# A change to a kernel

A Trainium2 kernel in raw Bass. Each change is traced through the code before it is run; then its result is given, and at the end why.

## The inputs

From the reference program:

~~~python
D_MODEL = 1024
BATCH = 1
SEQ = 128
DEPTH = 1
DEC_BATCH = 1
DEC_SEQ = 512
PAST_LEN = 128
GRID_W = 64
HEAD_DIM = 64
N_Q_HEADS = 8
N_KV_HEADS = 2
GROUP = N_Q_HEADS // N_KV_HEADS
ATTN_WIDTH = N_Q_HEADS * HEAD_DIM
KV_WIDTH = N_KV_HEADS * HEAD_DIM
RG_WIDTH = D_MODEL - ATTN_WIDTH
RG_BLOCKS = 8
RG_BLOCK = RG_WIDTH // RG_BLOCKS
CONV_W = 4
C_LRU = 8.0
N_EXPERTS = 16
CAP_FACTOR = 2
D_EXPERT = 1024
Q_BLOCK = 128
ROPE_THETA = 10000.0
NORM_EPS = 1e-6
ALPHA = (2.0 * DEPTH) ** 0.25
BETA = (8.0 * DEPTH) ** -0.25
IN_WIDTH = ATTN_WIDTH + 2 * KV_WIDTH + 2 * RG_WIDTH
kernel_name = "hybrid_gqa_rglru_ec_moe_diffusion_step"
_drawn_inputs = setup_inputs
def setup_inputs(seed: int = 0) -> dict:
    key = jax.random.key(seed)
    ks = jax.random.split(key, 32)
    nrm = lambda k, s, sc: jax.random.normal(k, s, jnp.float32) * sc
    D = D_MODEL
    u = jax.random.uniform(ks[15], (DEPTH, 2, RG_WIDTH), jnp.float32, 0.9, 0.999)
    s = u ** (1.0 / C_LRU)
    rg_lambda = jnp.log(s) - jnp.log1p(-s)
    return {
        'x_prompt': nrm(ks[0], (BATCH, SEQ, D), 1.0),
        'x_sample': nrm(ks[1], (DEC_BATCH, DEC_SEQ, D), 1.0),
        'cache_k': nrm(ks[2], (DEC_BATCH, DEPTH, PAST_LEN, N_KV_HEADS, HEAD_DIM), 1.0),
        'cache_v': nrm(ks[3], (DEC_BATCH, DEPTH, PAST_LEN, N_KV_HEADS, HEAD_DIM), 1.0),
        'state_h': nrm(ks[4], (DEC_BATCH, DEPTH, 2, RG_WIDTH), 0.5),
        'c': nrm(ks[5], (DEC_BATCH, D), 1.0),
        'c_ctx': nrm(ks[6], (D,), 1.0),
        'w_mod': nrm(ks[7], (DEPTH, D, 6 * D), D ** -0.5),
        'b_mod': nrm(ks[8], (DEPTH, 6 * D), 0.02),
        'w_in': nrm(ks[9], (DEPTH, D, IN_WIDTH), D ** -0.5),
        'q_norm_g': 1.0 + nrm(ks[10], (DEPTH, HEAD_DIM), 0.02),
        'k_norm_g': 1.0 + nrm(ks[11], (DEPTH, HEAD_DIM), 0.02),
        'conv_w': nrm(ks[12], (DEPTH, CONV_W, RG_WIDTH), CONV_W ** -0.5),
        'conv_b': nrm(ks[13], (DEPTH, RG_WIDTH), 0.02),
        'w_rg_a': nrm(ks[14], (DEPTH, 2, RG_BLOCKS, RG_BLOCK, RG_BLOCK), RG_BLOCK ** -0.5),
        'b_rg_a': nrm(ks[16], (DEPTH, 2, RG_WIDTH), 0.02),
        'w_rg_x': nrm(ks[17], (DEPTH, 2, RG_BLOCKS, RG_BLOCK, RG_BLOCK), RG_BLOCK ** -0.5),
        'b_rg_x': nrm(ks[18], (DEPTH, 2, RG_WIDTH), 0.02),
        'rg_lambda': rg_lambda,
        'w_out': nrm(ks[19], (DEPTH, D, D), BETA * D ** -0.5),
        'ln1_g': 1.0 + nrm(ks[20], (DEPTH, D), 0.02),
        'ln1_b': nrm(ks[21], (DEPTH, D), 0.02),
        'w_router': nrm(ks[22], (DEPTH, D, N_EXPERTS), D ** -0.5),
        'w_gate_up': nrm(ks[23], (DEPTH, N_EXPERTS, D, 2 * D_EXPERT), D ** -0.5),
        'w_down': nrm(ks[24], (DEPTH, N_EXPERTS, D_EXPERT, D), BETA * D_EXPERT ** -0.5),
        'ln2_g': 1.0 + nrm(ks[25], (DEPTH, D), 0.02),
        'ln2_b': nrm(ks[26], (DEPTH, D), 0.02),
    }
def setup_inputs(seed=0):
    import zlib
    import numpy as np
    out = dict(_drawn_inputs(seed))
    spreads = {}
    factors = {'cache_k': 7.295,
     'cache_v': 7.531,
     'q_norm_g': 8.0,
     'k_norm_g': 7.863,
     'b_rg_a': 21.993,
     'b_rg_x': 6.879,
     'ln2_b': 2.803}
    for name, (base, spread) in spreads.items():
        noise = np.random.default_rng([zlib.crc32(name.encode()), seed]).standard_normal(out[name].shape)
        drawn = base * np.exp(spread * noise) if base else spread * noise
        out[name] = __import__('jax').numpy.asarray(drawn.astype(out[name].dtype))
    for name, factor in factors.items():
        out[name] = (out[name] * factor).astype(out[name].dtype)
    return out
~~~

## The kernel

This version passes the check below. Parts that the changes do not touch are left out, as marked.

~~~python
from contextlib import ExitStack
import numpy as np
import concourse.bass as bass
from concourse import mybir
F32 = mybir.dt.float32
F32R = mybir.dt.float32r
U32 = mybir.dt.uint32
ALU = mybir.AluOpType
ACT = mybir.ActivationFunctionType
AX = mybir.AxisListType
P = 128
D = 1024
# ... lines 13 to 18 stand in the diff
HD, NQ, NKV = 64, 8, 2
QW, KVW = NQ * HD, NKV * HD
QKV = QW + 2 * KVW
RG = 512
RJ = RG // P
NE, CAP_S, CAP_P = 16, 64, 16
SL = CAP_S + CAP_P
# ... lines 26 to 28 left out
SCALE = HD ** -0.5
C_LRU = 8.0
MG = 33
GRID_W = 64
RING = 8
WR = 8
EB = 4
GU_PIECES = 8
E_PIECES = 3 * KC
# ... lines 38 to 45 stand in the diff
        _build(nc, ctx, t)
def _build(nc, ctx, t):
    def sem(name):
        return ctx.enter_context(nc.semaphore(name))
# ... lines 50 to 53 left out
    Dz = Cz + 20736
    Ez = Dz + 65536
    Fz = Ez + 40960
    assert Fz + 40960 <= nc.sbuf_usable_end
    small = [base]
    def at(name, shape, off, dt=F32):
        return nc.alloc_sbuf_tensor_at(name, shape, dt, offset=off)
# ... lines 61 to 71 left out
    iota_tok = consts[:, P + 256:P + 256 + NT]
    cols = tile("cols", [P, R_END])
# ... lines 74 to 94 left out
    idx_slot = tile("idx_slot", [SL, NE + 1])
# ... lines 96 to 102 left out
    topf = tile("topf", [NE, SL])
    ring = at("ring", [P, RING, 1024], Bz)
    xt = at("xt", [P, CH, D], Cz)
    XRW = 648
    xr = at("xr", [P, RJ, XRW], Cz)
# ... lines 108 to 113 stand in the diff
    thx = [at("thx0", [P, RJ, NT], Dz + 2 * B10), at("thx1", [P, RJ, NT], Ez + 2 * B10)]
    hst = [at("hst0", [P, RJ, NT], Dz + 3 * B10), at("hst1", [P, RJ, NT], Dz + 4 * B10)]
    b_row = at("b_row", [MG, D], Dz + 5 * B10)
    m_row = [at("m_row0", [MG, D], Dz + 5 * B10 + 4096), at("m_row1", [MG, D], Dz + 5 * B10 + 8192)]
    Hh = at("Hh", [P, KC, NT], Ez, F32R)
    Hl = at("Hl", [P, KC, NT], Ez + 20480, F32R)
# ... lines 120 to 137 left out
    h2T = at("h2T", [P, KC, P], Fz + 8192)
    G1 = [at("G1s", [P, D], Fz + 12288), at("G1p", [P, D], Fz + 16384)]
    ln1g = at("ln1g", [P, D], Fz + 20480)
    ln1b = at("ln1b", [P, D], Fz + 24576)
# ... lines 142 to 147 stand in the diff
    G2 = at("G2", [SL, D], Fz + 32768)
    ysc = at("ysc", [SL, D], Fz + 36864)
    o = Dz
    Xh, Xl, Yh, Yl, ST = [], [], [], [], []
# ... lines 152 to 165 left out
    PS = ctx.enter_context(nc.psum_tensor("PS", [P, 4096], F32))
    def bank(b, lo=0, hi=512, rows=P):
        return PS[0:rows, 512 * b + lo:512 * b + hi]
    rt_w = t["w_router"][0].rearrange("(k p) e -> p k e", p=P)
    w_mod_v = t["w_mod"][0].rearrange("(k p) (g n) -> p k g n", p=P, n=D)
    w_in_v = t["w_in"][0].rearrange("(k p) n -> p k n", p=P)
# ... lines 172 to 174 left out
    mods_dram = nc.dram_tensor("mods_scratch", (4, 2, D), F32, kind="Internal").ap()
    h2_dram = nc.dram_tensor("h2_scratch", (NT, D), F32, kind="Internal").ap()
    y_s = t["y_sample"][0].rearrange("(c p) d -> p c d", p=P)
    x_s = t["x_sample"][0].rearrange("(c p) d -> p c d", p=P)
# ... lines 179 to 184 stand in the diff
    mod_used, mrow_ok, mrow_t, modT_ok = sem("mod_used"), sem("mrow_ok"), sem("mrow_t"), sem("modT_ok")
    var_ok, rstd_ok, xn_ok = sem("var_ok"), sem("rstd_ok"), sem("xn_ok")
    h_t, hmod_ok, h_lo = sem("h_t"), sem("hmod_ok"), sem("h_lo")
    split_hi, split_lo, wa_used = sem("split_hi"), sem("split_lo"), sem("wa_used")
    q_ps, q_free, sq_ok, v_ok, ss_ok, rs_ok = sem("q_ps"), sem("q_free"), sem("sq_ok"), sem("v_ok"), sem("ss_ok"), sem("rs_ok")
    qr_ok, qk_t, qk_ok = sem("qr_ok"), sem("qk_t"), sem("qk_ok")
# ... lines 191 to 197 stand in the diff
    s_ps, nmax_ok, exp_ok, prob_ok, pt_ps, pt_ok, pv_ps, cat_hi, cat_lo = (
        sem("s_ps"), sem("nmax_ok"), sem("exp_ok"), sem("prob_ok"), sem("pt_ps"), sem("pt_ok"), sem("pv_ps"),
        sem("cat_hi"), sem("cat_lo"))
    out_ps, out_free, g1_in, var2_ok, rstd2_ok, norm_ok, x1_ok, acc_ok = (
        sem("out_ps"), sem("out_free"), sem("g1_in"), sem("var2_ok"), sem("rstd2_ok"), sem("norm_ok"), sem("x1_ok"),
        sem("acc_ok"))
    mod2_in, sc2_in, h_ok, h_out = sem("mod2_in"), sem("sc2_in"), sem("h_ok"), [sem("h_out0"), sem("h_out1")]
    x2_t, h2_ok, lg_ps, lmax_ok, lexp_ok, aff_ok, aff_t = (sem("x2_t"), sem("h2_ok"), sem("lg_ps"), sem("lmax_ok"),
                                                           sem("lexp_ok"), sem("aff_ok"), sem("aff_t"))
    top_ok, top_t, slot_ok = sem("top_ok"), sem("top_t"), sem("slot_ok")
    idx_ready, tok_ready = sem("idx_ready"), sem("tok_ready")
    gathered, x_t = [sem("gathered0"), sem("gathered1")], sem("x_t")
    g2_in, pre_ok, W_hi, W_lo, W_used = sem("g2_in"), sem("pre_ok"), sem("W_hi"), sem("W_lo"), sem("W_used")
    X_hi, X_lo, act_ok, hrow_ok, ht_ps, ht_hi, ht_lo = (
        sem("X_hi"), sem("X_lo"), sem("act_ok"), sem("hrow_ok"), sem("ht_ps"), sem("ht_hi"), sem("ht_lo"))
    y_ok, y_hi, y_lo, cb_ps, cb_free = sem("y_ok"), sem("y_hi"), sem("y_lo"), sem("cb_ps"), sem("cb_free")
    last_ps, last_add = sem("last_ps"), sem("last_add")
    ln2_in, var3_ok, rstd3_ok, norm3_ok, y_out, pool_out = (
        sem("ln2_in"), sem("var3_ok"), sem("rstd3_ok"), sem("norm3_ok"), sem("y_out"), sem("pool_out"))
    stored = sem("stored")
# ... lines 218 to 224 stand in the diff
        bm_rows = t["b_mod"][0].rearrange("(r p) -> r p", p=P)
        for r0, src in ((R_C, t["c"][0].rearrange("(r p) -> r p", p=P)),
# ... lines 227 to 234 left out
            sp.dma_start(ring[r0:r0 + src.shape[0], 7, 0:P], src).then_inc(rows_in, 16)
            if r0 == R_C:
                sp.dma_start(consts[:], t["consts"]).then_inc(const_in, 16)
        def stream(u, dst, src):
            v = u - 4
            if u == 3:
                sp.wait_ge(rows_t, 1)
            if v >= U_O:
# ... lines 243 to 250 stand in the diff
        def slots(u, w=1024):
# ... lines 252 to 269 stand in the diff
                    src = w_gu_v[e][:, 2 * (unit % 4):2 * (unit % 4) + 2, m, unit // 4, :]
                    dst = ring[:, 2 * (unit % 4):2 * (unit % 4) + 2, 512 * m:512 * m + 512]
                else:
                    src = w_dn_v[e][:, 2 * (unit - 8) + m, :]
# ... lines 274 to 280 stand in the diff
                sp.wait_ge(W_lo, i * BODY_PIECES + (2 * m + 2))
                expert_dma((m + 4) % 12, EB * i + (m + 4) // 12)
        for m in range(12 * EB - 4):
            sp.wait_ge(W_lo, (NE // EB - 1) * BODY_PIECES + 2 * m + 2)
            expert_dma((m + 4) % 12, NE - EB + (m + 4) // 12)
        for c in range(CH):
            sp.wait_ge(y_out, c + 1)
            sp.dma_start(y_s[:, c, :] if c < PC else t["y_prompt"][0], xt[:, c, :]).then_inc(stored, 16)
        sp.wait_ge(stored, 16 * CH)
    @block.gpsimd
    def _(pool):
        seq = [0]
        def link(ins):
            seq[0] += 1
            ins.then_inc(pool_seq, 1)
            pool.wait_ge(pool_seq, seq[0])
# ... lines 297 to 317 left out
        for g, w in ((0, t["w_rg_a"]), (1, t["w_rg_x"])):
            for h in range(2):
                for d in range(2):
                    pool.dma_start(BD[64 * h:64 * h + 64, 8 * g + 4 * d:8 * g + 4 * d + 4, 64 * h:64 * h + 64],
# ... lines 322 to 328 stand in the diff
                pool.dma_start(b_row[row:row + 1, :], t["b_mod"][:, (m + 2) * D:(m + 3) * D]).then_inc(brow_in, 16)
            pool.wait_ge(mod_row, m + 1)
            for s, row in ((0, 0), (1, 32)):
                pool.dma_start(mods_dram[m, s:s + 1, :], m_row[m % 2][row:row + 1, :]).then_inc(row_out[m % 2], 16)
        pool.wait_ge(h_done, 2)
        for d, col in ((0, NT - 1), (1, N_S)):
# ... lines 335 to 348 stand in the diff
            pool.dma_start(dst[:], src.partition_broadcast(P)).then_inc(done, 16)
        def rstds(c, done):
            link(pow_mhalf(rstd[:, c:c + 1], mv[:, c, 1:2], 1, 1.0))
            pool.tensor_scalar(nmr[:, c:c + 1], mv[:, c, 0:1], rstd[:, c:c + 1], -1.0, ALU.mult, ALU.mult).then_inc(done, 1)
# ... lines 353 to 355 left out
        for c in range(CH):
            pool.wait_ge(var2_ok, 2 * c + 1)
            rstds(c, rstd2_ok)
            if c == PC:
                pool.dma_start(sc2[1][:], mods_dram[2, 1].partition_broadcast(P)).then_inc(sc2_in, 16)
            if c:
                h_store(c - 1)
# ... lines 363 to 372 stand in the diff
            pool.tensor_copy(idx_now[b][:], idx_u[:, e]).then_inc(idx_ready, 1)
            pool.wait_ge(idx_ready, count)
# ... lines 375 to 377 left out
        def y_parts(b, count, e1):
            pool.wait_ge(y_ok, count)
            pool.tensor_copy(tok_now[:], idx_slot[:, e1]).then_inc(tok_ready, 1)
            pool.wait_ge(tok_ready, count)
            wait_taker()
            pool.tensor_scalar(ST[b][:], iota_tok[0:SL, :], tok_now[:], None, ALU.is_equal)
            pool.wait_ge(y_hi, count)
# ... lines 385 to 390 stand in the diff
                    pool.wait_ge(x_t, 2 * EB * i + 2 * b)
                    gather((b + 1) % 2, bass.ds(EB * i + (b + 1), 1), EB * i + (b + 2))
                else:
# ... lines 394 to 400 stand in the diff
        for c in range(CH):
            pool.wait_ge(var3_ok, c + 1)
# ... lines 403 to 405 left out
    def pt_evac(act, u):
# ... lines 407 to 410 left out
        if c < PC:
            act.activation(PT[:, :, c * P:(c + 1) * P], PS[:, 2048:2048 + NT].rearrange("p (k n) -> p k n", k=5),
                           ACT.Copy).then_inc(pt_ok, 1)
        else:
            act.activation(PTp[:], PS[:, 2048:2048 + P], ACT.Copy).then_inc(pt_ok, 1)
    def cat_evac(act, j):
        act.wait_ge(pv_ps, 2 * j + 2)
# ... lines 418 to 423 stand in the diff
        act.wait_ge(nb_ok, 1)
        act.wait_ge(ct_zero, 1)
# ... lines 426 to 442 stand in the diff
            if k >= 2:
                act.wait_ge(h_lo, k - 1)
            act.activation(hmod[k % 2][:, 0:N_S], bank(4 + 2 * (k % 2)), ACT.Identity,
# ... lines 446 to 452 stand in the diff
            act.activation(qT[:, :, o:o + P], bank(4).rearrange("p (j n) -> p j n", j=4), ACT.Copy)
            o = c * P if c < PC else N_S + PAST
            act.activation(kT[:, :, o:o + P], bank(5, 0, 256).rearrange("p (j n) -> p j n", j=2), ACT.Copy).then_inc(qk_ok, 1)
# ... lines 456 to 462 stand in the diff
                act.wait_ge(ss_ok, c)
            act.activation(sq[:, 0:QW], bank(b), ACT.Square)
            act.activation(sq[:, QW:QW + KVW], bank(b + 1, 0, KVW), ACT.Square).then_inc(sq_ok, 1)
            act.activation(V[:, c if c < PC else 5, :], bank(b + 1, KVW, 2 * KVW), ACT.Copy).then_inc(v_ok, 1)
# ... lines 467 to 469 left out
        act.wait_ge(pads_ok, 1)
        for j in range(8):
# ... lines 472 to 508 stand in the diff
            act.wait_ge(nmax_ok, u + 1)
            if u >= 3:
                act.wait_ge(pt_ps, u - 2)
            act.activation(prob[u % 3][:, 0:w], PS[:, 1024 * (u % 2):1024 * (u % 2) + w], ACT.Exp,
                           bias=nmax[:, u % 2:u % 2 + 1], scale=SCALE, accum_out=ssum[:, u % 2:u % 2 + 1]).then_inc(exp_ok, 1)
            if u >= 1:
# ... lines 515 to 524 stand in the diff
            return act.activation(dst, src, ACT.Identity, bias=nmr[:, c:c + 1], scale=rstd[:, c:c + 1])
        def h2_evac(c):
# ... lines 527 to 559 left out
        with act.Fori(0, NE // EB) as i:
            for b in range(EB):
                for q in range(E_PIECES):
# ... lines 563 to 576 left out
                    if q in T_STEP:
                        h = T_STEP.index(q)
                        act.wait_ge(ht_ps, 2 * EB * i + (2 * b + h + 1))
                        act.activation(HTh[:, 4 * h:4 * h + 4, :], bank(6, 0, 4 * SL).rearrange("p (k s) -> p k s", k=4),
                                       ACT.Copy).then_inc(ht_hi, 1)
# ... lines 582 to 586 left out
    def _(pe):
        def three(out, w, x, first, last):
            pe.matmul(out, w[0], x[0], start=first, stop=False)
            pe.matmul(out, w[1], x[0], start=False, stop=False)
            return pe.matmul(out, w[0], x[1], start=False, stop=last)
        pe.wait_ge(rows_in, 16 * 9)
# ... lines 593 to 599 stand in the diff
                for half in range(2):
                    last = pe.matmul(bank(b + half, rows=MG), cT[:, k, :],
                                     ring[:, k, 512 * half:512 * half + 512], start=(k == 0), stop=(k == KC - 1))
                last.then_inc(mod_used, 1)
# ... lines 604 to 635 left out
        for c in range(CH):
# ... lines 637 to 649 left out
            last.then_inc(q_ps, 1)
            if c >= 2:
                qk_transposes(c - 2)
        for j in range(8):
# ... lines 654 to 657 left out
            else:
                pe.wait_ge(r_ok, j - 1)
            for k in range(KC):
# ... lines 661 to 668 stand in the diff
            if j == 1:
                qk_transposes(CH - 1)
                pe.wait_ge(qk_ok, CH)
# ... lines 672 to 677 left out
        for n in range(16):
            d, g, j = n // 8, (n // 4) % 2, n % 4
            b = 2 * ((n + 1) % 2)
            if n < 2:
                pe.wait_ge(r_ok, 7 + n)
            else:
# ... lines 684 to 699 stand in the diff
            rows = slice(64 * (h % 2), 64 * (h % 2) + 64)
            j, g, b = h // 2, h // (NQ // NKV), 2 * (u % 2)
            if u >= 2:
                pe.wait_ge(exp_ok, u - 1)
            if c < PC:
                q = qT[rows, j, c * P:(c + 1) * P]
                pe.matmul(bank(b), q, kT[rows, g, 0:N_S], start=True, stop=True)
                pe.matmul(bank(b + 1, 0, PAST), q, kT[rows, g, N_S:N_S + PAST], start=True, stop=True).then_inc(s_ps, 1)
            else:
                pe.matmul(bank(b, 0, N_P), qT[rows, j, N_S:NT], kT[rows, g, N_S + PAST:N_S + PAST + N_P],
                          start=True, stop=True).then_inc(s_ps, 1)
# ... lines 711 to 717 stand in the diff
            for k in range(5):
                pe.matmul(PS[r0:r0 + 64, 3072:3584], V[:, k, g * HD:(g + 1) * HD], PT[:, k, :],
                          start=(k == 0), stop=(k == 4))
            pe.matmul(PS[r0:r0 + 64, 3584:3584 + N_P], V[:, 5, g * HD:(g + 1) * HD], PTp[:],
# ... lines 722 to 746 left out
        def logits(c):
            pe.wait_ge(h2_ok, c + 1)
            for k in range(KC):
# ... lines 750 to 756 stand in the diff
            if c >= 2:
                pe.wait_ge(out_free, c - 1)
            for k in range(KC):
                if c == 0:
                    pe.wait_ge(split_lo, 16 + k + 1)
# ... lines 762 to 773 left out
        pe.wait_ge(aff_ok, 1)
        for c in range(CH):
# ... lines 776 to 781 stand in the diff
        def x_transposes(b, h, count):
            if h == 0:
# ... lines 784 to 792 left out
        for half in range(2):
            last = pe.matmul(bank(4 + half, rows=SL), ST[2][:, 0:SL], ST[2][:, 0:512], start=True, stop=True)
        last.then_inc(W_used, WR)
        def combine(out, n, pair):
            c, half = n // 2, n % 2
            for b in pair:
                lhs = ST[b][:, c * P:(c + 1) * P]
                pe.matmul(out, lhs, Yh[b][:, 512 * half:512 * half + 512], start=(b == pair[0]), stop=False)
                last = pe.matmul(out, lhs, Yl[b][:, 512 * half:512 * half + 512], start=False, stop=(b == pair[1]))
            return last
        with pe.Fori(0, NE // EB) as i:
            for b in range(EB):
                for q in range(E_PIECES):
# ... lines 806 to 842 left out
                    if r >= 0 and r % CB_EVERY == 0 and r // CB_EVERY < 10:
                        g = r // CB_EVERY
                        if g == 0:
# ... lines 846 to 859 stand in the diff
    def _(dve):
        seq = [0]
        def link(ins):
            seq[0] += 1
            ins.then_inc(dve_seq, 1)
            dve.wait_ge(dve_seq, seq[0])
# ... lines 866 to 890 left out
        dve.tensor_scalar(nsp[:, 0, :], acc, -1.0, None, ALU.mult).then_inc(nsp_ok, 1)
        dve.wait_ge(rstd_ok, 1)
        for c in range(CH):
            dve.tensor_scalar(xt[:, c, :], xt[:, c, :], mv[:, c, 0:1], rstd[:, c:c + 1],
                              ALU.subtract, ALU.mult).then_inc(xn_ok, 1)
        def mod_cols(g, b, w, plus):
            dve.wait_ge(mrow_t, g + 1)
            src = bank(b, 0, MG * KC).rearrange("p (k m) -> p k m", m=MG)
            for s_ in range(2):
# ... lines 900 to 916 stand in the diff
        dve.memset(xr[:, :, 646:648], 0.0).then_inc(pads_ok, 1)
# ... lines 918 to 921 left out
        for c in range(CH):
            b = 2 * (c % 2)
            dve.wait_ge(sq_ok, c + 1)
            dve.tensor_reduce(ssq[:, c % 2, :], heads(sq[:], 10), AX.X, ALU.add).then_inc(ss_ok, 1)
# ... lines 926 to 931 left out
            last = dve.tensor_tensor(heads(qn[:, QW:640], 2), heads(bank(b + 1, 0, KVW), 2),
# ... lines 933 to 935 left out
            dst = qn if c < PC else qr[c % 2]
# ... lines 937 to 942 left out
            if c < PC:
# ... lines 944 to 952 left out
                dve.tensor_tensor(t1, x1, cs(1), ALU.mult)
                link(dve.tensor_tensor(t2, x2, cs(0), ALU.mult))
                link(dve.tensor_tensor(y2, t1, t2, ALU.add))
            dve.tensor_copy(kd[c % 2][:].rearrange("p (g h d) -> p g h d", g=2, h=2),
# ... lines 957 to 963 stand in the diff
            dve.wait_ge(r_ok, j + 1)
            for o0, i0, w in ((0, 0, N_S), (N_S, 516, N_P)):
                def tap(m):
                    return xr[:, j, i0 + m:i0 + m + w]
# ... lines 968 to 970 left out
                for m in (1, 2):
                    link(dve.scalar_tensor_tensor(out, tap(m), cw[m], out, ALU.mult, ALU.add))
                last = dve.scalar_tensor_tensor(out, tap(3), cw[3], out, ALU.mult, ALU.add)
            last.then_inc(xc_ok, 1)
# ... lines 975 to 996 stand in the diff
                h0 = cols[:, R_H0 + 4 * d + j:R_H0 + 4 * d + j + 1]
                for o0, w, init in ((0, N_S, h0), (N_S, N_P, 0.0)):
                    a_, b_, h_ = (x_[:, j, o0:o0 + w] for x_ in (gate_r[d], gate_i[d], hst[d]))
                    if d:
                        a_, b_, h_ = a_[:, ::-1], b_[:, ::-1], h_[:, ::-1]
                    last = dve.tensor_tensor_scan(h_, a_, b_, init, ALU.mult, ALU.add)
# ... lines 1003 to 1013 stand in the diff
        for u in range(NQ * CH + 1):
            h, c = u // CH, u % CH
            if u < NQ * CH:
                w = NT if c < PC else N_P
# ... lines 1018 to 1021 left out
                dve.tensor_scalar(nmax[:, u % 2:u % 2 + 1], smax[:, u % 2:u % 2 + 1], -SCALE, None, ALU.mult).then_inc(nmax_ok, 1)
            if u:
                v = u - 1
                w = NT if v % CH < PC else N_P
                dve.wait_ge(exp_ok, u)
                link(dve.reciprocal(rsum[:, v % 2:v % 2 + 1], ssum[:, v % 2:v % 2 + 1]))
                dve.tensor_scalar(prob[v % 3][:, 0:w], prob[v % 3][:, 0:w], rsum[:, v % 2:v % 2 + 1], None,
# ... lines 1029 to 1039 stand in the diff
            dve.wait_ge(out_ps, c + 1)
            if c >= 2:
                dve.wait_ge(x2_t, c - 1)
                dve.wait_ge(h_out[c % 2], 16 * (c // 2))
            dve.tensor_tensor(h2[c % 2][:], PS[:, 1024 * (c % 2):1024 * (c % 2) + 1024], G1[0 if c < PC else 1][:],
                              ALU.mult).then_inc(out_free, 1)
            dve.wait_ge(x_again[c], 16)
            dve.wait_ge(out_free, c + 1)
# ... lines 1048 to 1092 left out
        dve.tensor_scalar(topf[:, CAP_S:SL], topi[:, CAP_S:SL], float(N_S), None, ALU.add).then_inc(top_ok, 1)
        dve.wait_ge(top_t, 1)
        dve.memset(idx_slot[:, 0:1], -1.0)
        dve.memset(g_slot[:, 0:1], 0.0)
        dve.tensor_copy(idx_u[:, 0:NE], bank(7, 0, NE, rows=SL))
# ... lines 1098 to 1103 stand in the diff
        def x_lo(b, h, count):
            dve.wait_ge(X_hi, count)
            dve.tensor_tensor(Xl[b][:, 4 * h:4 * h + 4, :], bank(6, 0, 4 * SL).rearrange("p (k s) -> p k s", k=4),
                              Xh[b][:, 4 * h:4 * h + 4, :].bitcast(F32), ALU.subtract).then_inc(X_lo, 1)
        def y_evac(count, e1, used):
            dve.wait_ge(W_used, used)
            dve.wait_ge(y_lo, count)
            dve.scalar_tensor_tensor(ysc[:], PS[0:SL, 2048:3072], g_slot[:, e1], G2[:], ALU.mult, ALU.mult).then_inc(y_ok, 1)
# ... lines 1112 to 1117 left out
        with dve.Fori(0, NE // EB) as i:
            for b in range(EB):
                for q in range(E_PIECES):
# ... lines 1121 to 1129 left out
                    if q in A_STEP:
                        h = A_STEP.index(q)
                        dve.wait_ge(act_ok, 2 * EB * i + (2 * b + h + 1))
                        dve.tensor_tensor(hrow[:], gate_act[:], bank(2 * h + 1, rows=SL), ALU.mult).then_inc(hrow_ok, 1)
                    if q in T_STEP:
                        h = T_STEP.index(q)
                        dve.wait_ge(ht_hi, 2 * EB * i + (2 * b + h + 1))
                        dve.tensor_tensor(HTl[:, 4 * h:4 * h + 4, :], bank(6, 0, 4 * SL).rearrange("p (k s) -> p k s", k=4),
                                          HTh[:, 4 * h:4 * h + 4, :].bitcast(F32), ALU.subtract).then_inc(ht_lo, 1)
                    p, r = n // 48, n % 48 - CB_START - CB_LAG
                    if r >= 0 and r % CB_EVERY == 0 and r // CB_EVERY < 10:
                        g = r // CB_EVERY
                        dve.wait_ge(cb_ps, 20 * i + (10 * p + g + 1))
# ... lines 1143 to 1148 stand in the diff
                b = 1024 * (c % 4)
                dve.wait_ge(last_ps, c + 1)
                dve.tensor_tensor(x, x, PS[:, b:b + 1024], ALU.add).then_inc(last_add, 1)
# ... lines 1152 to 1190 left out
~~~

## The check

Each version is built for the chip and then run in the instruction-level simulator with its race detector on. The run must end, and the outputs must be finite and agree with the reference within bounds. A version can fail by a data race, a semaphore race, a deadlock, NaN or inf, wrong values, a read of memory that it has not written, or a refusal by the build. The simulator fills memory that was never written with NaN and refuses most reads of bytes that still belong to an earlier tile.

## Change 1, to the kernel above

~~~diff
--- before.py
+++ after.py
@@ -13,6 +13,7 @@
 KC = D // P
 N_S, N_P = 512, 128
 NT = N_S + N_P
+HN = NT // 2
 CH = NT // P
 PC = CH - 1
 PAST = 128
@@ -38,8 +39,9 @@
 BODY_PIECES = EB * E_PIECES
 X_STEP, A_STEP, T_STEP, Y_STEP = (7, 11), (12, 20), (16, 22), 4
 PX_STEP, PT_STEP = (2, 6), (11, 18)
+RG_UNITS, W_UNITS = (5, 6, 7, 8), tuple(range(12, 36, 3))
 CB_START, CB_EVERY, CB_LAG = 7, 4, 4
-UNITS_A = (16 + 8 + 8 + 32 + 8) // 2
+UNITS_A = (16 + 8 + 24 + 8 + 8) // 2
 R_C, R_CTX, R_BM, R_CW, R_CB, R_BA, R_BX, R_LAM, R_H0, R_END = 0, 8, 16, 64, 80, 84, 92, 100, 108, 116
 def build(nc, t):
     with ExitStack() as ctx:
@@ -108,6 +110,7 @@
     gel = at("gel", [P, RJ, NT], Cz + 4 * RJ * XRW)
     WAh = at("WAh", [P, KC, 1024], Dz, F32R)
     WAl = at("WAl", [P, KC, 1024], Dz + 32768, F32R)
+    w_qkv = at("w_qkv", [P, KC, 1024], Dz + 32768)
     B10 = 4 * RJ * NT
     gate_r = [at("gate_r0", [P, RJ, NT], Dz), at("gate_r1", [P, RJ, NT], Ez)]
     gate_i = [at("gate_i0", [P, RJ, NT], Dz + B10), at("gate_i1", [P, RJ, NT], Ez + B10)]
@@ -142,6 +145,8 @@
     sc2 = [at("sc2s", [P, D], Fz + 28672), at("sc2p", [P, D], Fz + 12288)]
     sh2 = [at("sh2s", [P, D], Fz + 32768), at("sh2p", [P, D], Fz + 36864)]
     affw = at("affw", [NE, NT], Ez)
+    b5_row = at("b5_row", [MG, D], Fz + 36864)
+    m5_row = at("m5_row", [MG, D], Fz + 32768)
     Xg = [at("Xg0", [SL, D], Ez), at("Xg1", [SL, D], Ez + 4096)]
     Wl = at("Wl", [P, WR, 1024], Ez + 8192, F32R)
     Wh = at("Wh", [P, WR, 1024], Fz, F32R)
@@ -179,6 +184,7 @@
     rows_in, const_in, misc_in = sem("rows_in"), sem("const_in"), sem("misc_in")
     x_in = [sem(f"x_in{c}") for c in range(CH)]
     x_again = [sem(f"x_again{c}") for c in range(CH)]
+    w_qkv_in = [sem(f"w_qkv_in{m}") for m in range(4)]
     landed = [sem(f"landed{s}") for s in range(RING // 2)]
     cache_in = sem("cache_in")
     rows_t, ct_zero, ct_ok = sem("rows_t"), sem("ct_zero"), sem("ct_ok")
@@ -191,7 +197,7 @@
     r_ps, r_ok, pads_ok, xc_ok = sem("r_ps"), sem("r_ok"), sem("pads_ok"), sem("xc_ok")
     bd_zero, bd_in, g_ps, g_ok, th_ok, om_ok, sqr_ok = (sem("bd_zero"), sem("bd_in"), sem("g_ps"), sem("g_ok"), sem("th_ok"),
                                                          sem("om_ok"), sem("sqr_ok"))
-    rg_ok, h_done = sem("rg_ok"), sem("h_done")
+    rg_sum, rg_hi, rg_ok, h_done = sem("rg_sum"), sem("rg_hi"), sem("rg_ok"), sem("h_done")
     lam_e, nsp_ok, nb_ok = sem("lam_e"), sem("nsp_ok"), sem("nb_ok")
     brow_in, mod_row = sem("brow_in"), sem("mod_row")
     row_out = [sem("row_out0"), sem("row_out1")]
@@ -218,7 +224,7 @@
     dve_seq, pool_seq, hout = sem("dve_seq"), sem("pool_seq"), sem("hout")
     def landed_wait(eng, unit):
         eng.wait_ge(landed[unit % 4], 16 * (unit // 4 + 1))
-    U_Q, U_R, U_MB, U_O = 8, 12, 16, 32
+    U_R, U_MB, U_O, U_G = 8, 12, 24, 28
     block = ctx.enter_context(nc.Block())
     @block.sync
     def _(sp):
@@ -243,8 +249,8 @@
                 sp.wait_ge(split_lo, 16 + 2 * (v - U_O + 1))
             elif v >= U_MB:
                 sp.wait_ge(mod_used, 16 + 2 * (v - U_MB + 1))
-            elif v >= U_Q:
-                sp.wait_ge(split_lo, 2 * (v - U_Q + 1))
+            elif v >= U_R:
+                sp.wait_ge(split_lo, 8 + 2 * (v - U_R + 1))
             elif v >= 0:
                 sp.wait_ge(mod_used, 2 * (v + 1))
             sp.dma_start(dst, src).then_inc(landed[u % 4], 16)
@@ -252,18 +258,20 @@
             return ring[:, 2 * (u % 4):2 * (u % 4) + 2, 0:w]
         for u in range(8):
             stream(u, slots(u), w_mod_v[:, 2 * (u % 4):2 * (u % 4) + 2, u // 4, :])
-        for m in range(4):
-            stream(U_Q + m, slots(U_Q + m, QKV), w_in_v[:, 2 * m:2 * m + 2, 0:QKV])
-            if m == 0:
+            if u == 3:
+                for m in range(4):
+                    sp.dma_start(w_qkv[:, 2 * m:2 * m + 2, 0:QKV], w_in_v[:, 2 * m:2 * m + 2, 0:QKV]).then_inc(w_qkv_in[m], 16)
                 sp.dma_start(gqk[:, 0, :], t["q_norm_g"][0].partition_broadcast(P)).then_inc(misc_in, 16)
                 sp.dma_start(gqk[:, 1, :], t["k_norm_g"][0].partition_broadcast(P)).then_inc(misc_in, 16)
                 sp.dma_start(w_rt[:], rt_w).then_inc(misc_in, 16)
         for m in range(4):
             stream(U_R + m, slots(U_R + m), w_in_v[:, 2 * m:2 * m + 2, QKV:QKV + 2 * RG])
-        for m in range(16):
+        for m in range(12):
             stream(U_MB + m, slots(U_MB + m), w_mod_v[:, 2 * (m % 4):2 * (m % 4) + 2, 2 + m // 4, :])
         for m in range(4):
             stream(U_O + m, slots(U_O + m), w_out_v[:, 2 * m:2 * m + 2, :])
+        for m in range(4):
+            stream(U_G + m, slots(U_G + m), w_mod_v[:, 2 * m:2 * m + 2, 5, :])
         def expert_dma(unit, e):
             for m in range(2):
                 if unit < 8:
@@ -274,7 +282,7 @@
                     dst = ring[:, 2 * (unit % 4) + m, :]
                 sp.dma_start(dst, src).then_inc(landed[unit % 4], 16)
         for m in range(4):
-            sp.wait_ge(split_lo, 16 + 2 * (m + 1))
+            sp.wait_ge(mod_used, 40 + 2 * (m + 1))
             expert_dma(m, 0)
         with sp.Fori(0, NE // EB - 1) as i:
             for m in range(12 * EB):
@@ -322,7 +330,7 @@
                                    w[0, d, h::2].rearrange("j i o -> i j o")).then_inc(bd_in, 16)
         pool.wait_ge(r_ps, 8)
         link(pool.memset(b_row[:], 0.0))
-        for m in range(4):
+        for m in range(3):
             if m:
                 pool.wait_ge(mod_row, m)
             for row in (0, 32):
@@ -335,14 +343,17 @@
             pool.dma_start(t["new_h"][0, 0, d].rearrange("(j p) -> p j", p=P), hst_out[:, d, :],
                            allow_slow_non_contiguous=True
                            ).then_inc(hout, 16)
-        pool.wait_ge(rg_ok, 1)
+        link(pool.tensor_tensor(hst[0][:], hst[0][:], hst[1][:], ALU.add))
+        pool.wait_ge(r_ok, 8)
+        link(pool.tensor_tensor(hst[0][:], hst[0][:], gel[:], ALU.mult))
+        pool.memset(wait_scr[:], 0.0).then_inc(rg_sum, 1)
         for c in range(CH):
             src = x_s[:, c, :] if c < PC else t["x_prompt"][0]
             pool.dma_start(xt[:, c, :], src).then_inc(x_again[c], 16)
         pool.wait_ge(cat_lo, 4)
         pool.wait_ge(cat_hi, 4)
         pool.wait_ge(row_out[0], 64)
-        pool.wait_ge(row_out[1], 64)
+        pool.wait_ge(row_out[1], 32)
         for dst, src in ((G1[0], mods_dram[0, 0]), (ln1g, t["ln1_g"][0]), (ln1b, t["ln1_b"][0]), (sc2[0], mods_dram[2, 0]),
                          (sh2[0], mods_dram[1, 0]), (G1[1], mods_dram[0, 1]), (sh2[1], mods_dram[1, 1])):
             done = mod2_in if dst in (sc2[0], sh2[0], G1[1], sh2[1]) else g1_in
@@ -363,10 +374,11 @@
             pool.wait_ge(var2_ok, 2 * c + 2)
             rstds(c, rstd2_ok)
         h_store(CH - 1)
-        pool.dma_start(G2[0:CAP_S, :], mods_dram[3, 0].partition_broadcast(CAP_S)).then_inc(g2_in, 16)
         pool.wait_ge(h_out[0], 48)
         pool.wait_ge(h_out[1], 32)
-        pool.dma_start(G2[CAP_S:SL, :], mods_dram[3, 1].partition_broadcast(CAP_P)).then_inc(g2_in, 16)
+        link(pool.memset(b5_row[:], 0.0))
+        for row in (0, 32):
+            pool.dma_start(b5_row[row:row + 1, :], t["b_mod"][:, 5 * D:6 * D]).then_inc(brow_in, 16)
         def wait_taker():
             pool.tensor_tensor(wait_scr[:], mhalf[:, 0:1], mhalf[:, 0:1], ALU.mult)
         def gather(b, e, count):
@@ -385,6 +397,12 @@
             pool.tensor_tensor(Yl[b][:], ysc[:], Yh[b][:].bitcast(F32), ALU.subtract).then_inc(y_lo, 1)
         pool.wait_ge(slot_ok, 1)
         gather(0, slice(0, 1), 1)
+        pool.wait_ge(mod_row, 4)
+        for s, row in ((0, 0), (1, 32)):
+            pool.dma_start(mods_dram[3, s:s + 1, :], m5_row[row:row + 1, :]).then_inc(row_out[1], 16)
+        pool.wait_ge(row_out[1], 64)
+        pool.dma_start(G2[0:CAP_S, :], mods_dram[3, 0].partition_broadcast(CAP_S)).then_inc(g2_in, 16)
+        pool.dma_start(G2[CAP_S:SL, :], mods_dram[3, 1].partition_broadcast(CAP_P)).then_inc(g2_in, 16)
         with pool.Fori(0, NE // EB) as i:
             for b in range(EB):
                 if b:
@@ -394,7 +412,6 @@
                     pool.wait_ge(x_t, 2 * EB * i + 1)
                     gather(1, bass.ds(EB * i + 1, 1), EB * i + 2)
                 y_parts((b - 1) % EB, EB * i + (b + 1), bass.ds(EB * i + b, 1))
-        y_parts(EB - 1, NE + 1, slice(NE, NE + 1))
         pool.wait_ge(x_t, 2 * NE + 2)
         pool.dma_start(ln2g[:], t["ln2_g"][0].partition_broadcast(P)).then_inc(ln2_in, 16)
         pool.dma_start(ln2b[:], t["ln2_b"][0].partition_broadcast(P)).then_inc(ln2_in, 16)
@@ -418,6 +435,7 @@
         act.activation(Hh[:, j, :], PS[:, 3072:3072 + NT], ACT.Copy).then_inc(cat_hi, 1)
     @block.scalar
     def _(act):
+        act.wait_ge(rows_in, 16 * 9)
         for c in range(CH):
             src = x_s[:, c, :] if c < PC else t["x_prompt"][0]
             act.dma_start(xt[:, c, :], src).then_inc(x_in[c], 16)
@@ -426,17 +444,14 @@
         act.activation(cT[:, :, 0], cols[:, R_C:R_C + 8], ACT.Silu).then_inc(ct_ok, 1)
         act.activation(cT[:, :, 32], cols[:, R_CTX:R_CTX + 8], ACT.Silu).then_inc(ct_ok, 1)
         act.activation(nsp[:, 2, :], lscr[:, 0, :], ACT.Exp, scale=-1.0).then_inc(lam_e, 1)
+        def split_w(n, src, w):
+            act.activation(WAh[:, n % 8, 0:w], src[:, n % 8, 0:w], ACT.Copy).then_inc(split_hi, 1)
+        for k in range(KC):
+            act.wait_ge(w_qkv_in[k // 2], 16)
+            split_w(k, w_qkv, QKV)
         for g in range(2):
             act.wait_ge(mod_used, KC * (g + 1))
             act.activation(m_rowA[g][:], PS[0:MG, 1024 * g:1024 * g + 1024], ACT.Copy).then_inc(mrow_ok, 1)
-        def split_w(n, w):
-            u = (U_Q + n // 2) if n < 16 else (U_O + (n - 16) // 2)
-            landed_wait(act, u)
-            if 8 <= n < 15:
-                act.wait_ge(wa_used, n - 7)
-            if n == 15:
-                act.wait_ge(q_ps, CH)
-            act.activation(WAh[:, n % 8, 0:w], ring[:, n % 8, 0:w], ACT.Copy).then_inc(split_hi, 1)
         act.wait_ge(modT_ok, 2)
         for k in range(KC):
             act.wait_ge(h_t, k + 1)
@@ -446,7 +461,6 @@
                            bias=modT[:, 0, 0, k:k + 1], scale=modT[:, 1, 0, k:k + 1])
             act.activation(hmod[k % 2][:, N_S:NT], bank(5 + 2 * (k % 2), 0, N_P), ACT.Identity,
                            bias=modT[:, 0, 1, k:k + 1], scale=modT[:, 1, 1, k:k + 1]).then_inc(hmod_ok, 1)
-            split_w(k, QKV)
         def qk_evac(c):
             act.wait_ge(qk_t, c + 1)
             o = c * P if c < PC else N_S
@@ -456,7 +470,12 @@
         for c in range(CH):
             if c == CH - 1:
                 for n in range(8, 16):
-                    split_w(n, 1024)
+                    landed_wait(act, U_R + (n - 8) // 2)
+                    if n < 15:
+                        act.wait_ge(wa_used, n - 7)
+                    else:
+                        act.wait_ge(q_ps, CH)
+                    split_w(n, ring, 1024)
             act.wait_ge(q_ps, c + 1)
             b = 2 * (c % 2)
             if c >= 1:
@@ -472,37 +491,37 @@
             act.wait_ge(r_ps, j + 1)
             b = 2 * ((j + 1) % 2)
             if j < RJ:
-                act.activation(xr[:, j, 2:2 + N_S], bank(b), ACT.Copy)
-                act.activation(xr[:, j, 518:518 + N_P], bank(b + 1, 0, N_P), ACT.Copy).then_inc(r_ok, 1)
+                act.activation(xr[:, j, 2:2 + HN], bank(b, 0, HN), ACT.Copy)
+                act.activation(xr[:, j, 2 + HN:2 + N_S], bank(b + 1, 0, N_S - HN), ACT.Copy)
+                act.activation(xr[:, j, 518:518 + N_P], bank(b + 1, N_S - HN, HN), ACT.Copy).then_inc(r_ok, 1)
             else:
-                act.activation(gel[:, j - RJ, 0:N_S], bank(b), ACT.Gelu_apprx_tanh)
-                act.activation(gel[:, j - RJ, N_S:NT], bank(b + 1, 0, N_P), ACT.Gelu_apprx_tanh).then_inc(r_ok, 1)
+                act.activation(gel[:, j - RJ, 0:HN], bank(b, 0, HN), ACT.Gelu_apprx_tanh)
+                act.activation(gel[:, j - RJ, HN:NT], bank(b + 1, 0, HN), ACT.Gelu_apprx_tanh).then_inc(r_ok, 1)
             if j == 1:
                 qk_evac(CH - 1)
                 act.wait_ge(qk_t, CH + 1)
                 act.activation(kT[:, :, N_S:N_S + PAST], bank(5, 0, 256).rearrange("p (j n) -> p j n", j=2),
                                ACT.Copy).then_inc(qk_ok, 1)
-        for n in range(16):
-            d, g, j = n // 8, (n // 4) % 2, n % 4
-            act.wait_ge(g_ps, n + 1)
-            b = 2 * ((n + 1) % 2)
-            dst = (gate_r if g == 0 else gate_i)[d]
-            bias = cols[:, (R_BA if g == 0 else R_BX) + 4 * d + j:(R_BA if g == 0 else R_BX) + 4 * d + j + 1]
-            act.activation(dst[:, j, 0:N_S], bank(b), ACT.Sigmoid, bias=bias)
-            act.activation(dst[:, j, N_S:NT], bank(b + 1, 0, N_P), ACT.Sigmoid, bias=bias).then_inc(g_ok, 1)
-        act.wait_ge(nsp_ok, 1)
-        act.wait_ge(g_ok, 16)
         for d in range(2):
+            for n in range(8 * d, 8 * d + 8):
+                g, j = (n // 4) % 2, n % 4
+                act.wait_ge(g_ps, n + 1)
+                b = 2 * ((n + 1) % 2)
+                dst = (gate_r if g == 0 else gate_i)[d]
+                col = (R_BA if g == 0 else R_BX) + 4 * d + j
+                act.activation(dst[:, j, 0:N_S], bank(b), ACT.Sigmoid, bias=cols[:, col:col + 1])
+                act.activation(dst[:, j, N_S:NT], bank(b + 1, 0, N_P), ACT.Sigmoid, bias=cols[:, col:col + 1]).then_inc(g_ok, 1)
+            act.wait_ge(nsp_ok, 1)
+            act.wait_ge(g_ok, 8 * d + 4)
             for j in range(RJ):
                 act.activation(thx[d][:, j, :], gate_r[d][:, j, :], ACT.Tanh, scale=nsp[:, 1, 4 * d + j:4 * d + j + 1])
             for j in range(RJ):
                 last = act.activation(gate_r[d][:, j, :], gate_r[d][:, j, :], ACT.Exp,
                                       scale=nsp[:, 0, 4 * d + j:4 * d + j + 1])
             last.then_inc(th_ok, 1)
-        for d in range(2):
             act.wait_ge(om_ok, d + 1)
             act.activation(thx[d][:], thx[d][:], ACT.Sqrt).then_inc(sqr_ok, 1)
-        act.wait_ge(rg_ok, 1)
+        act.wait_ge(h_done, 2)
         for u in range(NQ * CH):
             h, c = u // CH, u % CH
             w = NT if c < PC else N_P
@@ -515,10 +534,16 @@
                 pt_evac(act, u - 1)
             if c == 2 and h % 2 == 0 and h >= 2:
                 cat_evac(act, h // 2 - 1)
-            if c == 2:
-                n = 16 + h
-                landed_wait(act, U_O + h // 2)
-                act.activation(WAh[:, h, :], ring[:, h, :], ACT.Copy).then_inc(split_hi, 1)
+            if u in RG_UNITS:
+                j = RG_UNITS.index(u)
+                act.wait_ge(rg_sum, 1)
+                act.activation(Hh[:, 4 + j, :], hst[0][:, j, :], ACT.Copy).then_inc(rg_hi, 1)
+            if u in W_UNITS:
+                k = W_UNITS.index(u)
+                if k == 0:
+                    act.wait_ge(rg_ok, RJ)
+                landed_wait(act, U_O + k // 2)
+                split_w(16 + k, ring, 1024)
         pt_evac(act, NQ * CH - 1)
         cat_evac(act, 3)
         def norm(dst, src, c):
@@ -593,7 +618,7 @@
         pe.wait_ge(const_in, 16)
         pe.transpose(bank(7, 0, R_END), ring[0:R_END, 7, 0:P], ident[0:R_END, 0:R_END]).then_inc(rows_t, 1)
         def mod_group(g, u0):
-            b = [0, 2, 4, 6, 4, 6][g]
+            b = [0, 2, 4, 6, 4, 0][g]
             for k in range(KC):
                 if k % 2 == 0:
                     landed_wait(pe, u0 + k // 2)
@@ -661,8 +686,8 @@
                 if j == 0:
                     pe.wait_ge(split_lo, 8 + k + 1)
                 w = (WAh[:, k, j * P:(j + 1) * P], WAl[:, k, j * P:(j + 1) * P])
-                three(bank(b), w, (Hh[:, k, 0:N_S], Hl[:, k, 0:N_S]), k == 0, k == KC - 1)
-                last = three(bank(b + 1, 0, N_P), w, (Hh[:, k, N_S:NT], Hl[:, k, N_S:NT]), k == 0, k == KC - 1)
+                three(bank(b, 0, HN), w, (Hh[:, k, 0:HN], Hl[:, k, 0:HN]), k == 0, k == KC - 1)
+                last = three(bank(b + 1, 0, HN), w, (Hh[:, k, HN:NT], Hl[:, k, HN:NT]), k == 0, k == KC - 1)
             last.then_inc(r_ps, 1)
             if j == 0:
                 qk_transposes(CH - 2)
@@ -684,16 +709,15 @@
                 pe.wait_ge(g_ok, n - 1)
             if n < 4:
                 pe.wait_ge(xc_ok, j + 1)
+            if n == 8:
+                pe.wait_ge(qk_ok, CH + 1)
+                mod_group(2, U_MB)
             w = BD[:, 8 * g + 4 * d + j, :]
             pe.matmul(bank(b), w, XC[:, j, 0:N_S], start=True, stop=True)
             pe.matmul(bank(b + 1, 0, N_P), w, XC[:, j, N_S:NT], start=True, stop=True).then_inc(g_ps, 1)
-        pe.wait_ge(qk_ok, CH + 1)
-        mod_group(2, U_MB)
         mod_group(3, U_MB + 4)
         pe.wait_ge(mod_row, 1)
         mod_group(4, U_MB + 8)
-        pe.wait_ge(mod_row, 2)
-        mod_group(5, U_MB + 12)
         pe.wait_ge(g_ok, 16)
         def scores(u):
             h, c = u // CH, u % CH
@@ -711,7 +735,7 @@
         def values(h):
             pe.wait_ge(pt_ok, (h + 1) * CH)
             if h == 0:
-                pe.wait_ge(mod_row, 4)
+                pe.wait_ge(mod_row, 2)
             elif h % 2 == 0:
                 pe.wait_ge(cat_lo, h // 2)
             g, r0 = h // (NQ // NKV), 64 * (h % 2)
@@ -750,7 +774,7 @@
                 last = pe.matmul(bank(6, c * NE, (c + 1) * NE), h2T[:, k, :], w_rt[:, k, :], start=(k == 0), stop=(k == KC - 1))
             last.then_inc(lg_ps, 1)
         pe.wait_ge(cat_lo, 4)
-        pe.wait_ge(rg_ok, 1)
+        pe.wait_ge(rg_ok, RJ)
         pe.wait_ge(misc_in, 48)
         for c in range(CH):
             b = 2 * (c % 2)
@@ -776,6 +800,8 @@
             out = PS[0:NE, 3584 + c * P:3584 + (c + 1) * P] if c < PC else PS[0:NE, 3072 + 256:3072 + 384]
             last = pe.transpose(out, aff[:, c, :], ident)
         last.then_inc(aff_t, 1)
+        pe.wait_ge(out_free, CH)
+        mod_group(5, U_G)
         pe.wait_ge(top_ok, 1)
         pe.transpose(bank(7, 0, NE, rows=SL), topf[:], ident[0:NE, 0:NE])
         pe.transpose(bank(7, 16, 16 + NE, rows=SL), topv[:], ident[0:NE, 0:NE]).then_inc(top_t, 1)
@@ -846,14 +872,23 @@
                             pe.wait_ge(y_lo, EB * i + (2 * p + 2))
                         pe.wait_ge(cb_free, 20 * i + (10 * p + g + 1))
                         combine(bank(7), g, (2, 3) if p == 0 else (0, 1)).then_inc(cb_ps, 1)
+        pe.wait_ge(hrow_ok, 2 * NE + 2)
+        def combine_one(n, b):
+            c, half = n // 2, n % 2
+            lhs = ST[b][:, c * P:(c + 1) * P]
+            pe.matmul(bank(n % 8), lhs, Yh[b][:, 512 * half:512 * half + 512], start=(b == 2), stop=False)
+            return pe.matmul(bank(n % 8), lhs, Yl[b][:, 512 * half:512 * half + 512], start=False, stop=(b == 3))
+        for n in range(4):
+            combine_one(n, 2)
         pe.wait_ge(y_lo, NE + 2)
-        pe.wait_ge(hrow_ok, 2 * NE + 2)
         pe.wait_ge(cb_free, 20 * (NE // EB) + 1)
         pe.wait_ge(X_lo, 2 * NE + 2)
         for n in range(2 * CH):
             if n == 8:
                 pe.wait_ge(last_add, 1)
-            last = combine(bank(n % 8), n, (2, 3))
+            if n >= 4:
+                combine_one(n, 2)
+            last = combine_one(n, 3)
             if n % 2:
                 last.then_inc(last_ps, 1)
     @block.vector
@@ -900,17 +935,18 @@
                 last = dve.scalar_tensor_tensor(modT[:, w, s_, :], src[:, :, 32 * s_], plus,
                                                 cols[:, R_BM + 8 * g:R_BM + 8 * g + 8], ALU.add, ALU.add)
             last.then_inc(modT_ok, 1)
+        def split_lo_w(n, src, w):
+            dve.wait_ge(split_hi, n + 1)
+            dve.tensor_tensor(WAl[:, n % 8, 0:w], src[:, n % 8, 0:w], WAh[:, n % 8, 0:w].bitcast(F32),
+                              ALU.subtract).then_inc(split_lo, 1)
+        for k in range(KC):
+            split_lo_w(k, w_qkv, QKV)
         mod_cols(0, 4, 0, 0.0)
         mod_cols(1, 5, 1, 1.0)
-        def split_lo_w(n, w):
-            dve.wait_ge(split_hi, n + 1)
-            dve.tensor_tensor(WAl[:, n % 8, 0:w], ring[:, n % 8, 0:w], WAh[:, n % 8, 0:w].bitcast(F32),
-                              ALU.subtract).then_inc(split_lo, 1)
         for k in range(KC):
             dve.wait_ge(hmod_ok, k + 1)
             link(dve.tensor_copy(Hh[:, k, :], hmod[k % 2][:]))
             dve.tensor_tensor(Hl[:, k, :], hmod[k % 2][:], Hh[:, k, :].bitcast(F32), ALU.subtract).then_inc(h_lo, 1)
-            split_lo_w(k, QKV)
         dve.wait_ge(h_t, KC)
         dve.memset(xr[:, :, 0:2], 0.0)
         dve.memset(xr[:, :, 514:518], 0.0)
@@ -957,7 +993,7 @@
                             heads(qr[c % 2][:, QW:640], 2).unsqueeze(2).broadcast_to([P, 2, 2, HD])).then_inc(qr_ok, 1)
             if c == CH - 2:
                 for n in range(8, 16):
-                    split_lo_w(n, 1024)
+                    split_lo_w(n, ring, 1024)
         dve.wait_ge(qk_t, CH + 1)
         dve.wait_ge(pool_out, 32)
         for j in range(RJ):
@@ -975,22 +1011,19 @@
         def mod_row_sum(m):
             dve.wait_ge(mod_used, KC * (m + 3))
             dve.wait_ge(brow_in, 32 * (m + 1))
-            if m >= 2:
-                dve.wait_ge(row_out[m % 2], 32)
-            dve.scalar_tensor_tensor(m_row[m % 2][:], PS[0:MG, 2048 + 1024 * (m % 2):3072 + 1024 * (m % 2)],
-                                     1.0 if m == 2 else 0.0, b_row[:], ALU.add, ALU.add).then_inc(mod_row, 1)
+            if m == 2:
+                dve.wait_ge(row_out[0], 32)
+            out, bias, b = [(m_row[0], b_row, 2048), (m_row[1], b_row, 3072), (m_row[0], b_row, 2048), (m5_row, b5_row, 0)][m]
+            dve.scalar_tensor_tensor(out[:], PS[0:MG, b:b + 1024], 1.0 if m == 2 else 0.0, bias[:],
+                                     ALU.add, ALU.add).then_inc(mod_row, 1)
         dve.wait_ge(xc_ok, RJ)
         for d in range(2):
             dve.wait_ge(g_ok, 8 * (d + 1))
             link(dve.tensor_tensor(gate_i[d][:], gate_i[d][:], XC[:], ALU.mult))
-        for d in range(2):
             dve.wait_ge(th_ok, d + 1)
             link(dve.tensor_tensor(hst[d][:], gate_r[d][:], gate_r[d][:], ALU.mult))
             dve.scalar_tensor_tensor(thx[d][:].rearrange("p j n -> p (j n)"), hst[d][:].rearrange("p j n -> p (j n)"), 1.0,
                                      thx[d][:].rearrange("p j n -> p (j n)"), ALU.add, ALU.mult).then_inc(om_ok, 1)
-        mod_row_sum(0)
-        for d in range(2):
-            mod_row_sum(1 + d)
             dve.wait_ge(sqr_ok, d + 1)
             link(dve.tensor_tensor(gate_i[d][:], thx[d][:], gate_i[d][:], ALU.mult))
             for j in range(RJ):
@@ -1003,11 +1036,8 @@
             link(last)
             col = NT - 1 if d == 0 else N_S
             dve.tensor_copy(hst_out[:, d, :], hst[d][:, :, col]).then_inc(h_done, 1)
-        link(dve.tensor_tensor(hst[0][:], hst[0][:], hst[1][:], ALU.add))
-        link(dve.tensor_tensor(hst[0][:], hst[0][:], gel[:], ALU.mult))
-        link(dve.tensor_copy(Hh[:, 4:8, :], hst[0][:]))
-        dve.tensor_tensor(Hl[:, 4:8, :], hst[0][:], Hh[:, 4:8, :].bitcast(F32), ALU.subtract).then_inc(rg_ok, 1)
-        mod_row_sum(3)
+            mod_row_sum(d)
+        mod_row_sum(2)
         def cat_lo_evac(j):
             dve.wait_ge(cat_hi, j + 1)
             dve.tensor_tensor(Hl[:, j, :], PS[:, 3072:3072 + NT], Hh[:, j, :].bitcast(F32), ALU.subtract).then_inc(cat_lo, 1)
@@ -1029,11 +1059,14 @@
                                   ALU.mult).then_inc(prob_ok, 1)
             if u < NQ * CH and c == 3 and h % 2 == 0 and h >= 2:
                 cat_lo_evac(h // 2 - 1)
-            if u < NQ * CH and c == 3:
-                dve.wait_ge(split_hi, 16 + h + 1)
+            if u in RG_UNITS:
+                j = RG_UNITS.index(u)
+                dve.wait_ge(rg_hi, j + 1)
+                dve.tensor_tensor(Hl[:, 4 + j, :], hst[0][:, j, :], Hh[:, 4 + j, :].bitcast(F32), ALU.subtract).then_inc(rg_ok, 1)
+            if u - 1 in W_UNITS:
                 dve.wait_ge(row_out[0], 64)
-                dve.wait_ge(row_out[1], 64)
-                dve.tensor_tensor(WAl[:, h, :], ring[:, h, :], WAh[:, h, :].bitcast(F32), ALU.subtract).then_inc(split_lo, 1)
+                dve.wait_ge(row_out[1], 32)
+                split_lo_w(16 + W_UNITS.index(u - 1), ring, 1024)
         cat_lo_evac(3)
         def residual(c):
             x = xt[:, c, :]
@@ -1098,6 +1131,7 @@
         dve.tensor_copy(idx_u[:, NE:NE + 1], bank(7, 0, 1, rows=SL))
         dve.tensor_copy(idx_slot[:, 1:NE + 1], bank(7, 0, NE, rows=SL))
         dve.tensor_copy(g_slot[:, 1:NE + 1], bank(7, 16, 16 + NE, rows=SL)).then_inc(slot_ok, 1)
+        mod_row_sum(3)
         dve.memset(Yh[2][:].bitcast(F32), 0.0).then_inc(cb_free, 1)
         dve.memset(Yl[2][:].bitcast(F32), 0.0).then_inc(y_lo, 1)
         dve.memset(ST[2][:].bitcast(F32), 0.0).then_inc(pre_ok, 1)
@@ -1143,6 +1177,9 @@
                         dst = xt[:, g // 2, 512 * (g % 2):512 * (g % 2) + 512]
                         dve.tensor_tensor(dst, dst, bank(7), ALU.add).then_inc(cb_free, 1)
         y_evac(NE + 1, slice(NE, NE + 1), NE * E_PIECES + WR)
+        dve.tensor_scalar(ST[3][:], iota_tok[0:SL, :], idx_slot[:, NE:NE + 1], None, ALU.is_equal)
+        dve.wait_ge(y_hi, NE + 1)
+        dve.tensor_tensor(Yl[3][:], ysc[:], Yh[3][:].bitcast(F32), ALU.subtract).then_inc(y_lo, 1)
         for c in range(CH + 1):
             if c < CH:
                 x = xt[:, c, :]
~~~

### Trace

1. The diff, in order.
- Constants: `HN = 320`, `RG_UNITS = (5..8)`, `W_UNITS = 12,15,..,33`, `UNITS_A = 32`.
- `w_qkv` at Dz+32768, the bytes of `WAl`; `b5_row` at Fz+36864 (`sh2p`, `ysc`); `m5_row` at Fz+32768 (`sh2s`, `G2`).
- New semaphores `w_qkv_in[4]`, `rg_sum`, `rg_hi`; `rg_ok` now counts to 4.
- SP: ring units renumbered, QKV weights sent to `w_qkv`, modulation group 5 moved behind the output weights.
- Pool: three b_mod rows in the early loop, the forward/backward sum and gel product on `hst[0]`, group 5's row and `G2` late, last `y_parts` removed.
- ACT: early QKV split, 320/320 evacuation of the R phase, gates and recurrence merged per d, `Hh[:, 4:8]` and output-weight splits spread over attention.
- PE: group 5 in banks 0-1 after the affinity transposes, group 2 at gate n=8, a split final combine.
- DVE: matching reorder, and the last expert's ST[3] and Yl[3].

2. Ring units. The counts are 8+4+12+4+4 = 32, which equals UNITS_A, a multiple of four. u=8 has v=4 and waits mod_used 10. u=12 has v=8 and waits split_lo 10; u=15 waits 16. u=16 has v=12, mod_used 18. u=24 has v=20, mod_used 34, and u=27 waits 40, the end of group 4. u=28 has v=24, split_lo 18; u=31 waits 24. The first expert DMA waits mod_used 42, the last 48. Every refill follows its slot's reader.

3. In-place QKV split. ACT copies `w_qkv[:, k]` to WAh after `w_qkv_in[k // 2]`. DVE subtracts into the same bytes after `split_hi` k+1. The address is equal element by element, so ACT has finished reading before the overwrite. Could QKV matmuls now see split_lo before Hl is written? Formerly split_lo k followed h_lo k on DVE; now it precedes it. The PE waits at lines 637-649 are left out, so this stays open. Any early tenants of Dz among lines 120-137 are also left out.

4. R phase. xr takes bank b 0..320 into 2..322, bank b+1 0..192 into 322..514, and bank b+1 192..320 into 518..646. The widths 320+192+128 make 640. The gel halves match.

5. Recurrence. ACT finishes gates 0..7, then waits nsp_ok and g_ok 12, emits th_ok 1, and waits om_ok 1. DVE needs g_ok 8 and th_ok 1 for om_ok 1, so no cycle forms. At PE n=8, group 2 uses banks 4-5 after `qk_ok` CH+1; its units need only the R splits. `mod_row_sum(0)` waits mod_used 24, already reachable. Group 4 reuses banks 4-5 after mod_row 1. `values(0)` writes banks 6-7 after mod_row 2, which is group 3's reader. Pool's third row waits mod_row 3, emitted after h_done 2, and Pool waits for h_done only afterwards, so it progresses.

6. Attention. Pool adds and multiplies with `link`, then raises rg_sum. At u=5 ACT evacuates PT for u=4, then writes `Hh[:, 4]`; DVE raised prob_ok 5 before waiting on rg_hi 1, so there is no cycle. rg_ok reaches 4 at u=8. At u=12 ACT waits rg_ok 4 before overwriting WAh, which closes the overlap with hst[0] (Dz+30720 to Dz+40960). DVE waits row_out 64 and 32 before overwriting m_row with WAl. DVE at u=13 waits split_hi 17, raised by ACT at u=12.

7. Group 5. Pool waits h_out 48 and 32, so all five h stores and hence the reads of sh2 are finished before the b5_row memset. Its row DMAs bring brow_in to 128. PE waits out_free 5 before banks 0-1. DVE writes m5_row after brow_in 128 and mod_used 48. Pool copies it out after mod_row 4, waits row_out[1] 64, and only then loads G2 over it. Closed.

8. DVE takes over the last expert. `y_evac(NE + 1, ...)` waits W_used for the whole run, so earlier ST[3] combines have passed on PE. DVE then writes ST[3] from `idx_slot[:, 16]`, waits y_hi 17, writes Yl[3] and raises y_lo. The preceding y_evac waited y_lo 17, so this increment makes 18 = NE+2. PE waits NE+2 before reading buffer 3. Closed.

9. The early part of the final combine. PE now does `pe.wait_ge(hrow_ok, 2 * NE + 2)` and then
`for n in range(4): combine_one(n, 2)`
before `pe.wait_ge(y_lo, NE + 2)`. It reads ST[2], Yh[2] and Yl[2]. Who wrote these last, and what does PE know about it?
The prologue's `dve.memset(Yl[2]...).then_inc(y_lo, 1)` gives y_lo 1. In body i, Pool's `y_parts((b - 1) % EB, EB * i + (b + 1), ...)` adds one each. For i=0, b=0 it fills buffer 3 and y_lo becomes 2. For i=3, b=1 it fills buffer 0 with count 14, y_lo 15; b=2 fills buffer 1, y_lo 16; b=3 fills buffer 2 with count 16, y_lo 17.
PE's last printed y_lo wait is `EB * i + (2 * p + 2)` with i=3, p=1: 12+4 = 16. That covers buffers 0 and 1, not the new buffer 2.

10. Does hrow_ok 34 carry y_lo 17? DVE raises hrow_ok at q=12 and q=20, after `act_ok`, whose loop target ends at 32. The loop makes 32 increments; the other two are in left-out lines, and the printed DVE tail has none, so 34 needs the last one at b=3, q=20. Before it DVE ran y_evac 16, which waits y_lo 16 and raises y_ok 16. Pool then copies the token index, writes ST[2], waits y_hi 16, and writes Yl[2] with y_lo 17. This runs beside DVE's later steps; the act_ok and hrow_ok lines wait on nothing from it.
Could the Pool gather supply the order? The next gather is issued before `y_parts` in each printed branch, so a landed gather says nothing about the following y_parts. After b=3 Pool issues no other work inside the loop.
Could DVE's y_evac 17 supply it? It waits y_lo 17 but sits after the loop, behind the last hrow_ok. The Trainium skill's overview says engines run in parallel and meet only through semaphores, so PE's later position gives no order.

11. Other effects of this placement: banks 0-3 hold the gate and up results, and hrow_ok 34 covers their last readers, so bank reuse is safe. The missing link is only Pool's writes of ST[2] and Yl[2] against PE's reads. A left-out PE wait (lines 806-842) could in principle reach 17, but the printed combine waits stop at 16. Previously `y_lo, NE + 2` stood before every read of buffer 2.

12. Forecast. Ring numbering, aliases, group 5 and the recurrence close. The printed code leaves expert 14's ST[2] and Yl[2], written by Pool, unordered with PE's first four `combine_one(n, 2)` calls. The race detector can report this even if the values happen to be ready. The open h_lo question of step 3 would be the same kind of fault, earlier, but is not established. A data race is expected.

Verdict before the run: it fails with a data race (chance of passing: 14 in 100).

### Result

The version failed with a data race.

~~~text
RaceCondition: Single-core race (core 0)
READ(ST2_156) without proper synchronization with prior op WRITE(ST2_156) which is Pool instruction #221, but this READ is only synchronized with Pool instructions through #216.
Prior Instruction I-1335 :  PL TensorScalarPtr out=[dt.float32r@ST2_156_set:[[640, 80], [1, 640]]] in=[dt.float32@consts_49_set+384:[[1024, 80], [1, 640]], dt.float32@tok_now_76_set:[[1, 80], [1, 1]]] op0=AluOpType.is_equal reverse0=False op1=AluOpType.bypass reverse1=False apply_transpose=False is_tensor_scalar_addr=False is_scalar_tensor_tensor=False is_tensor_tensor_scan=False negate_second_output=False 
Current Instruction I-5386 :  PE Matmult wait:S[hrow_ok]>=34 out=[dt.float32@PS_set:[[4096, 128], [1, 512]]] in=[dt.float32r@Yh2_154_set:[[1024, 80], [1, 512]], dt.float32r@ST2_156_set:[[640, 80], [1, 128]]] start_tensor_calc=True stop_tensor_calc=False tile_size=(128, 128) tile_position=(0, 0) 
~~~

## Trying a fix

Steps 9, 10 and 12 found this: Pool #221 (I-1335) is the `ST[2]` write, and I-5386 is the first `combine_one(n, 2)`, under `hrow_ok` >= 34. PE is synchronized only through Pool #216. It needs `y_lo` 17, raised after `ST[2]`, `Yh[2]` and `Yl[2]`.

~~~diff
--- before.py
+++ after.py
@@ -879,4 +879,5 @@
             pe.matmul(bank(n % 8), lhs, Yh[b][:, 512 * half:512 * half + 512], start=(b == 2), stop=False)
             return pe.matmul(bank(n % 8), lhs, Yl[b][:, 512 * half:512 * half + 512], start=False, stop=(b == 3))
+        pe.wait_ge(y_lo, NE + 1)
         for n in range(4):
             combine_one(n, 2)
~~~

One prologue increment and sixteen from Pool make `y_lo` 17, so `NE + 1` covers buffer 2. DVE's eighteenth increment follows its own wait for 17, so it cannot race. Pool's seventeenth needs only PE work inside the loop, hence no cycle. The early combines still precede the last expert's buffer 3. The remaining risk is a later fault in the tail, such as the `ln2g` load, which now follows no `y_parts` for expert 15; its address is left out. Chance of passing: 88 in 100.

The patched version passed the check.

The run confirms that the one added wait removes the race and that the `ln2g` load brought no fault in the simulator; the patched version was not run on a chip. The patch cures the fault. It gives up the overlap of the four early combines with Pool's last `y_parts` in the loop. "needs only PE work" is too narrow: that `y_parts` also waits for `y_ok` and `y_hi` 16. "Pool's seventeenth" is the seventeenth increment of `y_lo`; it is Pool's sixteenth.

## Why change 1 failed

The rule is from the Trainium skill's overview: engines run in parallel and synchronize only through semaphores, so DVE's `hrow_ok` cannot stand for Pool work that DVE had not waited for before it raised `hrow_ok`. Before the change, `pe.wait_ge(y_lo, NE + 2)` preceded every read of the final combine. A chip could therefore read stale `ST[2]`; not run.

The trace in hindsight. The forecast was right, by the true cause: steps 9 and 10 decided it. Step 5 is false in "then waits nsp_ok and g_ok 12, emits th_ok 1": the wait is `8 * d + 4`, so 4 for d=0 and 12 only for d=1; its conclusion stands. Step 11 is false in "stood before every read of buffer 2": the loop's pair (2, 3) read it under `y_lo` `EB * i + 2`; the wait stood before the final combine's reads. Its bank claim rested on left-out ACT reads, and step 10's two extra `hrow_ok` increments and its `y_evac` 16 on left-out lines. Step 3's open doubts about `h_lo` and the early tenants of `Dz` are settled for the simulator: the patched version keeps that order and those addresses and passes.

To carry over. When part of a step is moved ahead of an old wait, check that some wait still orders it after the last write of each buffer it reads. A wait on another engine's progress does not cover the writer unless that engine waited for the write, directly or through others, before it raised the count.
